# Two alternating buffers for the windowed-attention output sum, with the GpSimd hi/lo splits of it rescheduled

A Trainium2 kernel in raw Bass, reviewed for correctness before it was run.

## The reference

~~~python
import math
import jax, jax.numpy as jnp
from jax import lax
import numpy as np
D_MODEL = 1024
BATCH = 1
SEQ = 512
DEPTH = 2
N_MIXERS = 2
N_A = (DEPTH + 1) // 2
N_B = DEPTH // 2
A_HEADS = 16
A_KV_HEADS = 4
A_GROUP = A_HEADS // A_KV_HEADS
A_HEAD_DIM = 64
A_QKV = A_HEADS * A_HEAD_DIM + 2 * A_KV_HEADS * A_HEAD_DIM
WINDOW = 128
BLK = 128
B_HEADS = 16
Q_LORA = 384
KV_LORA = 256
NOPE_DIM = 64
ROPE_DIM = 32
V_DIM = 64
B_IN = Q_LORA + KV_LORA + ROPE_DIM
ROPE_THETA = 10000.0
D_FF = int(math.ceil(8 * D_MODEL / 3 / 256) * 256)
EPS = 1e-6
NEG = -1e30
kernel_name = "hybrid_swa_sink_alibi_mla_swiglu_encoder"
def _rmsnorm(x, g):
    x32 = x.astype(jnp.float32)
    y = x32 * lax.rsqrt(jnp.mean(x32 * x32, axis=-1, keepdims=True) + EPS)
    return (y * g.astype(jnp.float32)).astype(x.dtype)
def _alibi_slopes(n):
    return jnp.asarray(2.0 ** (-8.0 * np.arange(1, n + 1) / n), dtype=jnp.float32)
def _band(t, nb):
    pad = [(0, 0), (BLK, BLK)] + [(0, 0)] * (t.ndim - 2)
    tp = jnp.pad(t, pad).reshape((t.shape[0], nb + 2, BLK) + t.shape[2:])
    return jnp.concatenate([tp[:, :-2], tp[:, 1:-1], tp[:, 2:]], axis=2)
def _windowed_gqa(h, pos, w_qkv, sink, w_o):
    B, S, _ = h.shape
    nb = S // BLK
    qkv = h @ w_qkv
    q, k, v = jnp.split(qkv, [A_HEADS * A_HEAD_DIM, A_HEADS * A_HEAD_DIM + A_KV_HEADS * A_HEAD_DIM], axis=-1)
    q = q.reshape(B, nb, BLK, A_KV_HEADS, A_GROUP, A_HEAD_DIM) * (A_HEAD_DIM ** -0.5)
    kb = _band(k.reshape(B, S, A_KV_HEADS, A_HEAD_DIM), nb)
    vb = _band(v.reshape(B, S, A_KV_HEADS, A_HEAD_DIM), nb)
    qi = jnp.arange(nb)[:, None] * BLK + jnp.arange(BLK)[None, :]
    ki = (jnp.arange(nb)[:, None] - 1) * BLK + jnp.arange(3 * BLK)[None, :]
    mask = (jnp.abs(qi[:, :, None] - ki[:, None, :]) <= WINDOW) & (ki >= 0)[:, None, :] & (ki < S)[:, None, :]
    qpos = pos.reshape(B, nb, BLK)
    kpos = _band(pos, nb)
    dist = jnp.abs(qpos[:, :, :, None] - kpos[:, :, None, :]).astype(jnp.float32)
    slopes = _alibi_slopes(A_HEADS).reshape(A_KV_HEADS, A_GROUP)
    scores = jnp.einsum('bnqkgd,bnskd->bnkgqs', q, kb).astype(jnp.float32)
    scores = scores - slopes[None, None, :, :, None, None] * dist[:, :, None, None]
    scores = jnp.where(mask[None, :, None, None], scores, NEG)
    sink_col = jnp.broadcast_to(sink.astype(jnp.float32).reshape(1, 1, A_KV_HEADS, A_GROUP, 1, 1),
                                scores.shape[:-1] + (1,))
    p = jax.nn.softmax(jnp.concatenate([scores, sink_col], axis=-1), axis=-1)[..., :-1]
    out = jnp.einsum('bnkgqs,bnskd->bnqkgd', p.astype(vb.dtype), vb)
    return out.reshape(B, S, A_HEADS * A_HEAD_DIM) @ w_o
def _rope(t, pos):
    half = ROPE_DIM // 2
    inv_freq = ROPE_THETA ** (-jnp.arange(half, dtype=jnp.float32) * 2.0 / ROPE_DIM)
    ang = pos.astype(jnp.float32)[:, :, None] * inv_freq[None, None, :]
    cos = jnp.cos(ang)[:, :, None, :]
    sin = jnp.sin(ang)[:, :, None, :]
    t32 = t.astype(jnp.float32)
    t1, t2 = t32[..., :half], t32[..., half:]
    return jnp.concatenate([t1 * cos - t2 * sin, t1 * sin + t2 * cos], axis=-1).astype(t.dtype)
def _mla(h, pos, w_in, g_q, g_kv, w_uq, w_ukv, w_o):
    B, S, _ = h.shape
    nb = S // BLK
    lat = h @ w_in
    cq, ckv, k_rope = jnp.split(lat, [Q_LORA, Q_LORA + KV_LORA], axis=-1)
    cq = _rmsnorm(cq, g_q)
    ckv = _rmsnorm(ckv, g_kv)
    q = (cq @ w_uq).reshape(B, S, B_HEADS, NOPE_DIM + ROPE_DIM)
    kv = (ckv @ w_ukv).reshape(B, S, B_HEADS, NOPE_DIM + V_DIM)
    q_nope, q_rope = q[..., :NOPE_DIM], q[..., NOPE_DIM:]
    k_nope, v = kv[..., :NOPE_DIM], kv[..., NOPE_DIM:]
    q_rope = _rope(q_rope, pos)
    k_rope = _rope(k_rope[:, :, None, :], pos)
    k = jnp.concatenate([k_nope, jnp.broadcast_to(k_rope, (B, S, B_HEADS, ROPE_DIM))], axis=-1)
    q = jnp.concatenate([q_nope, q_rope], axis=-1) * ((NOPE_DIM + ROPE_DIM) ** -0.5)
    qb = q.reshape(B, nb, BLK, B_HEADS, NOPE_DIM + ROPE_DIM).transpose(1, 0, 2, 3, 4)
    def attend(qblk):
        s = jnp.einsum('bqhd,bkhd->bhqk', qblk, k).astype(jnp.float32)
        p = jax.nn.softmax(s, axis=-1)
        return jnp.einsum('bhqk,bkhd->bqhd', p.astype(v.dtype), v)
    o = lax.map(attend, qb)
    o = o.transpose(1, 0, 2, 3, 4).reshape(B, S, B_HEADS * V_DIM)
    return o @ w_o
def _swiglu(h, w_gu, w_down):
    g, u = jnp.split(h @ w_gu, 2, axis=-1)
    return (jax.nn.silu(g) * u) @ w_down
def setup_inputs(seed: int = 0) -> dict:
    key = jax.random.key(seed)
    ks = jax.random.split(key, 20)
    def w(k, shape, fan_in):
        return jax.random.normal(k, shape, jnp.float32) * (fan_in ** -0.5)
    def gain(k, shape):
        return 1.0 + 0.02 * jax.random.normal(k, shape, jnp.float32)
    x = jax.random.normal(ks[0], (BATCH, SEQ, D_MODEL), jnp.float32)
    offset = jax.random.randint(ks[1], (BATCH, 1), 0, 1024, dtype=jnp.int32)
    positions = offset + jnp.arange(SEQ, dtype=jnp.int32)[None, :]
    return {
        "x": x,
        "positions": positions,
        "norm_mix": gain(ks[2], (DEPTH, D_MODEL)),
        "norm_ffn": gain(ks[3], (DEPTH, D_MODEL)),
        "a_w_qkv": w(ks[4], (N_A, D_MODEL, A_QKV), D_MODEL),
        "a_sink": 0.5 * jax.random.normal(ks[5], (N_A, A_HEADS), jnp.float32),
        "a_w_o": w(ks[6], (N_A, A_HEADS * A_HEAD_DIM, D_MODEL), A_HEADS * A_HEAD_DIM),
        "b_w_in": w(ks[7], (N_B, D_MODEL, B_IN), D_MODEL),
        "b_g_q": gain(ks[8], (N_B, Q_LORA)),
        "b_g_kv": gain(ks[9], (N_B, KV_LORA)),
        "b_w_uq": w(ks[10], (N_B, Q_LORA, B_HEADS * (NOPE_DIM + ROPE_DIM)), Q_LORA),
        "b_w_ukv": w(ks[11], (N_B, KV_LORA, B_HEADS * (NOPE_DIM + V_DIM)), KV_LORA),
        "b_w_o": w(ks[12], (N_B, B_HEADS * V_DIM, D_MODEL), B_HEADS * V_DIM),
        "ffn_w_gu": w(ks[13], (DEPTH, D_MODEL, 2 * D_FF), D_MODEL),
        "ffn_w_down": w(ks[14], (DEPTH, D_FF, D_MODEL), D_FF),
        "final_norm": gain(ks[15], (D_MODEL,)),
    }
def reference(x, positions, norm_mix, norm_ffn, a_w_qkv, a_sink, a_w_o, b_w_in, b_g_q, b_g_kv,
              b_w_uq, b_w_ukv, b_w_o, ffn_w_gu, ffn_w_down, final_norm):
    h = x
    for i in range(DEPTH):
        j = i // N_MIXERS
        hn = _rmsnorm(h, norm_mix[i])
        if i % N_MIXERS == 0:
            mix = _windowed_gqa(hn, positions, a_w_qkv[j], a_sink[j], a_w_o[j])
        else:
            mix = _mla(hn, positions, b_w_in[j], b_g_q[j], b_g_kv[j], b_w_uq[j], b_w_ukv[j], b_w_o[j])
        h = h + mix.astype(h.dtype)
        h = h + _swiglu(_rmsnorm(h, norm_ffn[i]), ffn_w_gu[i], ffn_w_down[i]).astype(h.dtype)
    return _rmsnorm(h, final_norm)
_drawn_inputs = setup_inputs
def setup_inputs(seed=0):
    import zlib
    import numpy as np
    out = dict(_drawn_inputs(seed))
    spreads = {}
    factors = {'norm_mix': 5.948,
     'norm_ffn': 2.866,
     'a_sink': 5.193,
     'b_g_q': 8.0,
     'b_g_kv': 8.0,
     'final_norm': 2.86}
    for name, (base, spread) in spreads.items():
        noise = np.random.default_rng([zlib.crc32(name.encode()), seed]).standard_normal(out[name].shape)
        drawn = base * np.exp(spread * noise) if base else spread * noise
        out[name] = __import__('jax').numpy.asarray(drawn.astype(out[name].dtype))
    for name, factor in factors.items():
        out[name] = (out[name] * factor).astype(out[name].dtype)
    return out
~~~

## The kernel before

This version passed the check below.

Parts that the change does not touch are left out, as marked.

~~~python
from contextlib import ExitStack
import numpy as np
import concourse.bass as bass
from concourse import mybir
F32 = mybir.dt.float32
F32R = mybir.dt.float32r
I32 = mybir.dt.int32
ALU = mybir.AluOpType
ACT = mybir.ActivationFunctionType
AX_X = mybir.AxisListType.X
P = 128
D = 1024
KD = D // P
T = 512
NT = T // P
HEADS = 16
GROUPS = 4
HG = HEADS // GROUPS
HD = 64
WINDOW = 128
QL, KVL, ROPE, NOPE = 384, 256, 32, 64
B_IN = QL + KVL + ROPE
QK = NOPE + ROPE
DFF = 2816
FB = DFF // P
HALF = FB // 2
EPS = 1e-6
MASKED = -1e36
SLOT = HALF * P
SA = 1 + 3 * P
C_K, C_V, C_Q, C_WOA = 0, 2, 4, 10
C_FFN0 = C_WOA + KD
C_FFN = 4 + 2 * KD
C_LAT = C_FFN0 + C_FFN
C_B = C_LAT + 4
C_WOB = C_B + 2 * GROUPS
C_FFN1 = C_WOB + KD
C_END = C_FFN1 + C_FFN
W_COLS = KD * P
W_DOWN = HALF * P
W_LAT = 2 * B_IN
W_UQ = QL // P * HG * QK
W_UKV = KVL // P * HG * 2 * HD
U_K, U_WOA = 0, 2
U_FFN0 = U_WOA + KD
U_B = U_FFN0 + C_FFN
U_WOB = U_B + 4 * GROUPS
U_FFN1 = U_WOB + KD
T_A = KD
A_KB = [(0, 2), (0, 3), (1, 3), (2, 2)]
A_T0 = [0, 2, 5, 8]
A_TG = 10
A_BLOCKS = GROUPS * NT
A_SCORE_BANKS = (0, 1, 2, 7)
# ... lines 55 to 58 left out
T_BPRE = T_A + A_TG * GROUPS
T_B = T_BPRE + 8
B_T = [[4, 5, 6, 7], [8, 9, 10, 11], [13, 14, 15, 17], [19, 20, 21, 22], [24, 25, 26, 27], [28, 29, 30, 31], [33, 34, 35, 37], [39, 40, 41, 42], [44, 45, 46, 47], [48, 49, 50, 51], [53, 54, 55, 57], [59, 60, 61, 62], [64, 65, 66, 67], [68, 69, 70, 71], [72, 73, 74, 75], [76, 77, 78, 79]]
B_Q = [[0, 1, 2, 3], [12, 16, 18, 23], [32, 36, 38, 43], [52, 56, 58, 63]]
T_FIN = T_B + 5 * HG * GROUPS
B_PROJ_Q = [[0, 1, 2, 3], [8, 9, 10, 11], [14, 16, 18, 19], [22, 24, 26, 27]]
B_PROJ_K = [[4, 6], [12, 13], [20, 21], [28, 29]]
B_PROJ_V = [[5, 7], [15, 17], [23, 25], [30, 31]]
B_FREED = [(1, 1), (1, 2), (1, 3), (1, 4), (0, 1), (0, 2), (0, 3), (0, 4), (1, 5), (1, 6), (1, 7), (1, 8), (0, 5), (0, 6), (1, 9), (0, 7), (1, 10), (0, 8), (1, 11), (1, 12), (0, 9), (0, 10), (1, 13), (0, 11), (1, 14), (0, 12), (1, 15), (1, 16), (0, 13), (0, 14), (0, 15), (0, 16)]
O_NORM0, O_A = 0, 1
O_NORM1 = O_A + 4 * GROUPS
O_B = O_NORM1 + 1
O_NORM3 = O_B + 2 * GROUPS
S_A = 16
S_B = S_A + 16 * GROUPS
INV_FREQ = np.float32(10000.0) ** (-np.arange(16, dtype=np.float32) * np.float32(2.0) / np.float32(32))
ROUND = 12582912.0
SLOPES = [float(np.float32(2.0 ** (-8.0 * (i + 1) / HEADS))) for i in range(HEADS)]
TAB_STEPS = 21
LRS_KV, LRS_Q = 6, 7
FFN_UNITS = FB - 2
UNITS_0 = HALF - 2
HK, HT = KD // 2, T // 2
QUART = HK * P
RAW_LAYER = FFN_UNITS + 2 * KD
def unit_of(layer, j):
    return FFN_UNITS * layer + j - 2
F_ORDER = list(range(2, HALF - 1)) + [0, 1] + list(range(HALF - 1, FB))
# ... lines 87 to 109 left out
def build(nc, x, positions, norm_mix, norm_ffn, a_w_qkv, a_sink, a_w_o, b_w_in, b_g_q, b_g_kv,
          b_w_uq, b_w_ukv, b_w_o, ffn_w_gu, ffn_w_down, final_norm, out):
    ctx = ExitStack()
    with ctx:
        place = {"at": (nc.sbuf_base + 63) // 64 * 64}
        top = nc.sbuf_usable_end
        def tile_at(name, shape, dtype, offset):
            size = 4 * int(np.prod(shape[1:]))
            assert offset + size <= top, (name, offset + size, top)
# ... lines 119 to 133 left out
        ot_lo = tile("ot_lo", [P, KD, T], F32R)
        scratch_size = 90 * 1024 + 512
        scratch = place["at"]
        place["at"] += scratch_size
        w_raw = [tile(f"w_raw{s}", [P, SLOT]) for s in range(2)]
        w_hi = [tile(f"w_hi{s}", [P, SLOT], F32R) for s in range(2)]
        w_lo = [tile(f"w_lo{s}", [P, SLOT], F32R) for s in range(2)]
        ident = tile("ident", [P, P])
        ones = tile("ones", [P, 2])
        rs_t = tile("rs_t", [P, T])
        rs_n = tile("rs_n", [P, 8])
        ms_n = tile("ms_n", [P, 3, 8])
        gains = tile("gains", [P, 4, KD, 1])
        g_q = tile("g_q", [P, QL // P])
        g_kv = tile("g_kv", [P, KVL // P])
        minus_sink = tile("minus_sink", [P, HEADS])
        q_gain = tile("q_gain", [P, HEADS // 2])
        sink_in = tile("sink_in", [P, HEADS])
        stat = tile("stat", [P, 3, 8])
        sums_n = tile("sums_n", [P, 8])
        lat_stat = tile("lat_stat", [P, 4, 8])
        q_scale = tile("q_scale", [P, NT])
        cos_n = tile("cos_n", [P, NT, ROPE])
        sin_n = tile("sin_n", [P, NT, ROPE])
        x_start = ot_start - 2 * 4 * KD * T
        w_start = scratch + scratch_size
        (x_n,) = region(ot_start, [("x_n", [P, NT, D], F32)])
        (gain_rows,) = region(scratch, [("gain_rows", [KD, P], F32)])
        (x_sq,) = region(scratch + 4 * 1024, [("x_sq", [P, NT, D], F32)])
        (q_tmp, aq_hi, aq_lo, ks_hi, ks_lo, kx_hi, kx_lo, s_a, apt_hi, apt_lo, av, oa_tmp, oa_sum,
         spare_hi, spare_lo) = \
            region(scratch, [
                ("q_tmp", [P, 2, T], F32), ("aq_hi", [P, 2, 2, T], F32R), ("aq_lo", [P, 2, 2, T], F32R),
                ("ks_hi", [P, 2, T], F32R), ("ks_lo", [P, 2, T], F32R),
                ("kx_hi", [P, 2, T], F32R), ("kx_lo", [P, 2, T], F32R),
                ("s_a", [P, 2, HG, SA], F32),
                ("apt_hi", [P, 2, 3, T], F32R), ("apt_lo", [P, 2, 3, T], F32R),
                ("av", [P, NT, GROUPS, 2 * HD], F32R), ("oa_tmp", [P, 2 * P], F32), ("oa_sum", [P, 2 * P], F32),
                ("spare_hi", [P, W_COLS], F32R), ("spare_lo", [P, W_COLS], F32R)])
        near = [tile_at(f"near{qb}", [P, 3 * P], F32, scratch + scratch_size + qb * 4 * SLOT + 4 * W_COLS)[0]
                for qb in range(NT)]
        (k_f,) = region(scratch + 36 * 1024, [("k_f", [P, 2, T], F32)])
        q_raw0, q_raw1, q_hi0, q_hi1, q_lo0, q_lo1 = region(scratch + 49184, [
            ("q_raw0", [P, W_COLS], F32), ("q_raw1", [P, W_COLS], F32),
            ("q_hi0", [P, W_COLS], F32R), ("q_hi1", [P, W_COLS], F32R),
            ("q_lo0", [P, W_COLS], F32R), ("q_lo1", [P, W_COLS], F32R)])
        q01_raw, q01_hi, q01_lo = (q_raw0, q_raw1), (q_hi0, q_hi1), (q_lo0, q_lo1)
        pos_k, pos_q, dist_i = region(ot_start + 16 * 1024, [
            ("pos_k", [P, T], I32), ("pos_q", [P, NT], I32), ("dist_i", [P, NT, 3 * P], I32)])
        pos_r, pos_f, inv_f, ang, turns, turns_hi, half_sin = region(scratch + 44 * 1024, [
            ("pos_r", [P, NT], I32), ("pos_f", [P, NT], F32), ("inv_f", [P, 16], F32), ("ang", [P, NT, 16], F32),
            ("turns", [P, NT, 16], F32), ("turns_hi", [P, NT, 16], F32), ("half_sin", [P, NT, 16], F32)])
        f_hi, f_lo, gate_up, gate_s, t_lo, raw_0, m1_u3 = region(ot_start, [
            ("f_hi", [P, HALF, T], F32R), ("f_lo", [P, HALF, T], F32R),
            ("gate_up", [P, 2, T], F32), ("gate_s", [P, T], F32),
            ("t_lo", [P, 4, HK, HT], F32R), ("raw_0", [P, 4 * QUART], F32), ("m1_u3", [P, T], F32)])
        gate_t, hid = gate_up[:, 0, :], gate_up[:, 1, :]
        (u2_m5,) = region(scratch + 46208, [("u2_m5", [P, T], F32)])
        t_hi, raw_1, s12 = region(scratch + 63488, [
            ("t_hi", [P, 4, HK, HT], F32R), ("raw_1", [P, 4 * QUART], F32), ("s12", [P, 2 * QUART], F32)])
        (s43,) = region(scratch + 48 * 1024, [("s43", [P, 2 * QUART], F32)])
        s_pair = (s43, s12)
        g1_hi, g1_lo = region(w_start, [("g1_hi", [P, 2 * QUART], F32R), ("g1_lo", [P, 2 * QUART], F32R)])
        (s_last,) = region(scratch + 54 * 1024, [("s_last", [P, 2 * QUART], F32)])
        (xg_b,) = region(scratch, [("xg_b", [P, 2, T], F32)])
        xg_pair = ((m1_u3[:], u2_m5[:]), (xg_b[:, 0, :], xg_b[:, 1, :]))
        t_sums = [t[:].rearrange("p (i n) -> p i n", i=4) for t in (s12, s_last)]
        raw_slot = (raw_0, raw_1)
        sq1, ss1, h_fin, g_fin = region(scratch + 48 * 1024, [
            ("sq1", [P, 2, T], F32), ("ss1", [P, T], F32),
            ("h_fin", [P, 2, T], F32), ("g_fin", [P, KD, P], F32)])
        (out_n,) = region(x_start, [("out_n", [P, NT, D], F32)])
        bq_hi, bq_lo, bk_hi, bk_lo = region(x_start, [
            ("bq_hi", [P, HG, T], F32R), ("bq_lo", [P, HG, T], F32R),
            ("bk_hi", [P, HG, T], F32R), ("bk_lo", [P, HG, T], F32R)])
        cq_hi, cq_lo, ckv_hi, ckv_lo, q_n, bv, o_tmp, o_sum, s_b, bpt_hi, bpt_lo, rope_a = region(scratch, [
            ("cq_hi", [P, QL // P, T], F32R), ("cq_lo", [P, QL // P, T], F32R),
            ("ckv_hi", [P, KVL // P, T], F32R), ("ckv_lo", [P, KVL // P, T], F32R),
# ... lines 212 to 219 left out
        banks = [ctx.enter_context(nc.psum_tensor(f"bank{i}", [P, T], F32)) for i in range(8)]
        lat_banks = [banks[b] for b in (0, 1, 2, 0, 1, 2, 2, 5)]
        first_q_banks = [banks[b] for b in (3, 6, 7, 1)]
        def sem(name):
            return ctx.enter_context(nc.semaphore(name))
# ... lines 225 to 351 left out
        G_HI = (w_hi[0][:, 0:2 * QUART], g1_hi[:], w_hi[1][:, 0:QUART], g3_hi)
        G_LO = (w_lo[0][:, 0:2 * QUART], g1_lo[:], w_lo[1][:, 0:QUART], g3_lo)
# ... lines 354 to 357 left out
        GROUPS_DONE = (1, 2, 4, 3)
# ... lines 359 to 374 left out
        K_ORDER = [6, 7, 4, 5, 0, 1, 2, 3]
        LAST = KD - 1
        T_HALVES = (slice(0, T // 2), slice(T // 2, T))
        OUT_HALVES = (slice(0, D // 2), slice(D // 2, D))
        LAST_BANKS, LAST_TURNS = (7, 6), (4, 2)
        late_sums = (banks[0][:, 0:4], banks[1][:, 0:4])
        K_HALVES = ((slice(W_COLS // 2, W_COLS), slice(0, W_COLS // 2)),
                    (slice(0, W_COLS // 2), slice(W_COLS // 2, W_COLS)))
        K_ROUNDS = ((slice(W_COLS // 2, W_COLS * 3 // 4), slice(W_COLS * 3 // 4, W_COLS), slice(0, W_COLS // 2)),
                    K_HALVES[1])
        X_BANKS = ((0, 1, 2, 3), (4, 5, 2, 3))
        K_BANKS = ((6, 7), (0, 1))
# ... lines 387 to 504 left out
        def _(pool):
# ... lines 506 to 556 left out
            def a_sink_column(b):
                pool.tensor_copy(s_a[:, b % 2, :, 0:1],
                                 minus_sink[:, b // NT * HG:(b // NT + 1) * HG].unsqueeze(2)).then_inc(sinkcol_ready, 1)
            pool.wait_ge(near_p, 3 * NT)
            pool.wait_ge(vec_consts, 2)
            pool.wait_ge(ks_ready, 2)
            a_sink_column(0)
            a_sink_column(1)
            def a_w_lo(c2, s):
                pool.wait_ge(w_hi_ready, 2 * c2 + s + 1)
                pool.wait_ge(w_ready, 2 * c2 + s)
                pool.tensor_tensor(w_lo[s][:, 0:W_COLS], w_raw[s][:, 0:W_COLS], f(w_hi[s][:, 0:W_COLS]), ALU.subtract)                     .then_inc(w_ready, 1)
            def a_last_w_lo(half):
                if half == 0:
                    pool.wait_ge(w_hi_ready, C_WOA + 2)
                    pool.wait_ge(w_ready, C_WOA + 1)
                cols = slice(half * W_COLS // 2, (half + 1) * W_COLS // 2)
                ins = pool.tensor_tensor(w_lo[1][:, cols], w_raw[1][:, cols], f(w_hi[1][:, cols]), ALU.subtract)
                if half:
                    ins.then_inc(w_ready, 1)
            def a_normalise(b, hd):
                u = 4 * b + hd
                if hd % 2 == 0:
                    pool.wait_ge(rsum_ready, u + 2)
                view = s_a[:, b % 2, hd, 1:1 + a_keys(b)[1] * P]
                pool.tensor_scalar(view, view, stat[:, 2, u % 8:u % 8 + 1], 1.0, ALU.mult, ALU.mult).then_inc(p_ready, 1)
            oa_sum_q = oa_sum[:].rearrange("p (a q) -> p a q", a=2)
            ot_lo_q = ot_lo[:].rearrange("p (g a) (n q) -> p g a n q", a=2, n=NT)
            ot_hi_q = ot_hi[:].rearrange("p (g a) (n q) -> p g a n q", a=2, n=NT)
            def a_o_split(b):
                pool.wait_ge(oa_read, b + 1)
                hi = ot_hi_q[:, b // NT, :, b % NT, :]
                pool.tensor_scalar(hi, oa_sum_q, 1.0, 1.0, ALU.mult, ALU.mult).then_inc(oa_rounded, 1)
                pool.wait_ge(oa_rounded, b + 1)
                pool.tensor_tensor(ot_lo_q[:, b // NT, :, b % NT, :], oa_sum_q, f(hi), ALU.subtract).then_inc(o_free, 1)
            def third_hi(c0):
                c = c0 + 2
                pool.wait_ge(w_in[0], landed(c // 2))
                pool.wait_ge(w_hi_ready, c)
                if c0 == C_WOA:
                    pool.wait_ge(w_used, C_Q + 1)
                else:
                    pool.wait_ge(proj_done, B_PROJ_Q[3][3] + 1)
                pool.tensor_scalar(third_block[c0][0], w_raw[0][:, 0:W_COLS], 1.0, 1.0, ALU.mult, ALU.mult) \
                    .then_inc(w_hi_ready, 1)
            for b in range(A_BLOCKS):
                g, n = divmod(b, NT)
                if n == 0:
                    if b >= 3:
                        a_o_split(b - 3)
                    a_normalise(b, 0)
                    a_normalise(b, 1)
                    if b == 0:
                        pool.wait_ge(w_in[0], 16 * (C_Q // 2) + 16)
                        pool.tensor_scalar(spare_hi[:], w_raw[0][:, 0:W_COLS], 1.0, 1.0, ALU.mult, ALU.mult) \
                            .then_inc(w_hi_ready, 1)
                    a_normalise(b, 2)
                    a_normalise(b, 3)
                    if b + 2 < A_BLOCKS:
                        a_sink_column(b + 2)
                    if g == GROUPS - 1:
                        a_last_w_lo(0)
                    elif g:
                        a_w_lo(C_Q // 2 + g, 1)
                elif n == 1:
                    a_normalise(b, 0)
                    a_normalise(b, 1)
                    a_normalise(b, 2)
                    a_normalise(b, 3)
                    if b >= 3:
                        a_o_split(b - 3)
                    if b + 2 < A_BLOCKS:
                        a_sink_column(b + 2)
                elif n == 2:
                    a_normalise(b, 0)
                    a_normalise(b, 1)
                    a_normalise(b, 2)
                    a_normalise(b, 3)
                    if b >= 3:
                        a_o_split(b - 3)
                    if g < GROUPS - 1:
                        a_w_lo(C_Q // 2 + g + 1, 0)
                    else:
                        a_last_w_lo(1)
                    if b + 2 < A_BLOCKS:
                        a_sink_column(b + 2)
                else:
                    a_normalise(b, 0)
                    a_normalise(b, 1)
                    a_normalise(b, 2)
                    a_normalise(b, 3)
                    if b + 2 < A_BLOCKS:
                        a_sink_column(b + 2)
                    if b >= 3:
                        a_o_split(b - 3)
                if b == 0:
                    w_split_hi(C_Q // 2, 1, W_COLS)
            a_o_split(A_BLOCKS - 3)
            third_hi(C_WOA)
            a_o_split(A_BLOCKS - 2)
            def wo_phase(n, c0):
                w_split_hi((c0 + 3) // 2, 1, W_COLS)
                for m in range(KD):
                    if m > 1:
                        w_split_hi((c0 + m + 2) // 2, m % 2, W_COLS)
                    sum_squares(n, m, m % 2, first=m == 0)
            def down_hi(layer, c0, half, m):
# ... lines 664 to 696 left out
            def early_split_hi(c0, s):
                pool.wait_ge(w_in[s], landed(c0 // 2 + 1))
                pool.wait_ge(w_used, c0)
                pool.tensor_scalar(early_hi[s], w_raw[s][:, 0:W_COLS], 1.0, 1.0, ALU.mult, ALU.mult).then_inc(w_hi_ready, 1)
            def ffn_half(layer, half, n, mid=None):
                c0 = (C_FFN0, C_FFN1)[layer]
# ... lines 703 to 786 left out
            def o_split(pair):
                pool.wait_ge(o_read, 2 * pair + 2)
                pool.tensor_scalar(ot_hi[:, pair, :], o_sum[:], 1.0, 1.0, ALU.mult, ALU.mult).then_inc(o_rounded, 1)
                pool.wait_ge(o_rounded, pair + 1)
                pool.tensor_tensor(ot_lo[:, pair, :], o_sum[:], f(ot_hi[:, pair, :]), ALU.subtract).then_inc(o_free, 1)
            def b_w_rest(g, s):
                c2 = C_B // 2 + g
# ... lines 794 to 865 left out
            pool.wait_ge(w_ready, C_WOB + 2)
            pool.tensor_tensor(lo, w_raw[0][:, 0:W_COLS], f(hi), ALU.subtract).then_inc(w_ready, 1)
            wo_phase(norms[3], C_WOB)
            ffn_half(1, 0, None)
            ffn_half(1, 1, norms[4])
        @block.scalar
        def _(act):
# ... lines 873 to 890 left out
            def x_high(half, pos):
                act.wait_ge(pt_done, 4 * half + pos // 2 + 1)
                k, src = x_part(half, pos)
                act.activation(x_hi[:, k, T_HALVES[half]], src, ACT.Copy, scale=gains[:, 0, k, :]).then_inc(half_hi, 1)
            def take_h(half, j):
                act.wait_ge(half_lo, 8 * half + 2 * j + 2)
                ks, src = x_pair(half, j)
                act.activation(h[:, ks, T_HALVES[half]], src, ACT.Copy).then_inc(h_act, 1)
            act.activation(lat_stat[:, 0, 1:2], sums_n[:, 1:2], ACT.Square)
            x_square(0)
# ... lines 901 to 921 left out
            for m in range(2):
                act.wait_ge(k_f_ready, m + 1)
                act.activation(ks_hi[:, m, :], k_f[:, m, :], ACT.Copy).then_inc(kp_hi_ready, GROUPS)
            def a_q_hi(m):
                act.wait_ge(q_tmp_ready, m + 1)
                if m >= 4:
                    act.wait_ge(s_done, 16 * (m // 2 - 1))
                act.activation(aq_hi[:, m // 2 % 2, m % 2, :], q_tmp[:, m % 2, :], ACT.Copy).then_inc(q_hi_ready, 1)
            def a_v_hi(t):
                if t < NT - 1:
# ... lines 932 to 934 left out
                bank = banks[6 - t % 2][:, t // 2 * GROUPS * HD:(t // 2 + 1) * GROUPS * HD]
                act.activation(av[:, t, :, 0:HD], bank.rearrange("p (g d) -> p g d", g=GROUPS), ACT.Copy,
                               scale=rs_n[:, 2 * t:2 * t + 1]).then_inc(v_hi_ready, 1)
            def a_exp(b, hd):
# ... lines 939 to 941 left out
                act.wait_ge(a_read, u + 1)
                view = s_a[:, b % 2, hd, 0:1 + a_keys(b)[1] * P]
                act.activation(view, view, ACT.Exp, scale=-1.0, bias=stat[:, 0, u % 8:u % 8 + 1],
                               accum_out=stat[:, 1, u % 8:u % 8 + 1]).then_inc(exp_ready, 1)
            def a_pt_hi(b, i):
                unit = a_unit(b, i)
                act.wait_ge(pt_done, unit + 1)
                if i == 0 and b >= 2:
                    act.wait_ge(o_done, b - 1)
                act.activation(apt_hi[:, b % 2, i, :], banks[3 + unit % 2][:], ACT.Copy).then_inc(pt_hi_ready, 1)
            def a_w_hi(c2, s):
                act.wait_ge(w_in[s], 16 * c2 + 16)
                act.wait_ge(w_used, 2 * c2 + s - 1)
                act.wait_ge(w_hi_ready, 2 * c2 + s)
                act.activation(w_hi[s][:, 0:W_COLS], w_raw[s][:, 0:W_COLS], ACT.Copy).then_inc(w_hi_ready, 1)
            def a_o_shift(b):
                act.wait_ge(o_done, b + 1)
                if b:
                    act.wait_ge(oa_read, b)
                act.activation(oa_tmp[0:HD, :], banks[5][HD:P, 0:2 * P], ACT.Copy)
                act.activation(oa_tmp[HD:P, :], banks[5][0:HD, 2 * P:4 * P], ACT.Copy).then_inc(o_hi_ready, 1)
            oa_sum_q = oa_sum[:].rearrange("p (a q) -> p a q", a=2)
            def a_o_hi(b):
                act.wait_ge(oa_read, b + 1)
                act.activation(ot_hi_q[:, b // NT, :, b % NT, :], oa_sum_q, ACT.Copy).then_inc(oa_rounded, 1)
            ot_hi_q = ot_hi[:].rearrange("p (g a) (n q) -> p g a n q", a=2, n=NT)
            act.wait_ge(rs_n_ready, 1)
            a_q_hi(0)
            a_q_hi(1)
            a_v_hi(0)
            a_exp(0, 0)
            a_exp(0, 1)
            a_v_hi(1)
            a_exp(0, 2)
            a_exp(0, 3)
            a_v_hi(2)
            a_v_hi(3)
            for b in range(1, A_BLOCKS):
                g, n = divmod(b, NT)
                if n == 0:
                    if b >= 3:
                        a_o_shift(b - 3)
                    if g:
                        a_q_hi(2 * g + 1)
                        a_w_hi(C_Q // 2 + g, 1)
                    a_pt_hi(b - 1, 0)
# ... lines 988 to 1032 left out
            def scaled(n, p):
# ... lines 1034 to 1037 left out
                act.activation(b1, h[:, p, :], ACT.Copy, scale=gains[:, n.gain, p, :])
                act.activation(b2, h[:, HK + p, :], ACT.Copy, scale=gains[:, n.gain, HK + p, :]).then_inc(xg_ready, 1)
            def t_high(n, p):
                act.wait_ge(t4_ready, 4 * (n.number // 2) + p + 1)
                act.activation(t_hi[:, :, p, :], t_sums[p % 2], ACT.Copy).then_inc(t_hi_ready, 1)
            def wo_phase(n):
                for m in range(KD):
# ... lines 1045 to 1050 left out
            def group_hi(layer, j, g):
# ... lines 1052 to 1067 left out
                else:
                    act.wait_ge(m_done, 7 * (u - 1) + (2, 4, 6, 7)[g])
                act.activation(G_HI[g], group_raw(u, r, g), ACT.Copy).then_inc(g_hi_ready, 1)
            def take_product(layer, j, which):
                u = unit_of(layer, j)
# ... lines 1073 to 1075 left out
                dst = (m1_u3[:, 0:HT], u2_m5[:, HT:T], u2_m5[:, 0:HT], m1_u3[:, HT:T])[which]
                act.activation(dst, banks[3 * (u % 2) + (0, 1, 0, 0)[which]][:, 0:HT], ACT.Copy).then_inc(m_read, 1)
            def silu(layer, j):
                if j < 2:
# ... lines 1080 to 1083 left out
            def f_high(layer, j):
                if j < 2:
                    act.wait_ge(proj_free, (U_FFN0, U_FFN1)[layer] + 2 + 2 * j)
                else:
                    act.wait_ge(hid_ready, unit_of(layer, j) + 1)
                act.activation(f_hi[:, j % HALF, :], hidden_to(layer, j)[:], ACT.Copy).then_inc(f_hi_ready, 1)
            def ffn_half(layer, half, n):
                j0, j1 = HALF * half, HALF * (half + 1)
# ... lines 1092 to 1142 left out
            def lat_copy(t):
                if t < NT - 1:
                    act.wait_ge(lat_done, t + 1)
                else:
                    act.wait_ge(w_used, C_LAT + 4)
                act.activation(lat[:, t, 0:QL], banks[2 * t][:, 0:QL], ACT.Copy).then_inc(lat_q_ready, 1)
            def lat_square(t):
                act.wait_ge(lat_q_ready, t + 1)
# ... lines 1151 to 1154 left out
            def b_pt_hi(unit, src, dst, scale):
                wait(act, pt_done, unit + 1)
                act.activation(dst, src, ACT.Copy, scale=scale).then_inc(pt_hi_ready, 1)
            def cq_high(half):
                for b in range(QL // P):
# ... lines 1160 to 1191 left out
            def b_q_hi(g, hd):
                u = T_B + B_Q[g][hd]
                act.wait_ge(pt_done, u + 1)
                act.activation(bq_hi[0:QK, hd, :], banks[3 + u % 2][0:QK, :], ACT.Copy).then_inc(pt_hi_ready, 1)
            bv_v = bv[:].rearrange("p t n d -> p (t n d)").rearrange("p (x c d) -> p x c d", c=4, d=HD)
            def b_v_hi(g, i):
# ... lines 1198 to 1209 left out
            act.wait_ge(krope_turned, 1)
            act.activation(krope_t[NOPE:QK, :], banks[0][0:ROPE, :], ACT.Copy).then_inc(krope_copied, 1)
            b_q_out(0, NT - 1)
            act.wait_ge(krope_copied, 1)
            act.activation(bk_hi[NOPE:QK, 0, :], krope_t[NOPE:QK, :], ACT.Copy).then_inc(krope_hi, 1)
            def krope_copy(hd):
                act.activation(bk_hi[NOPE:QK, hd, :], krope_t[NOPE:QK, :], ACT.Copy).then_inc(krope_hi, 1)
            def expo(hd, qb):
                u = HG * hd + qb
# ... lines 1219 to 1223 left out
            def pt_hi(hd, i):
                u = T_B + B_T[hd][i]
                act.wait_ge(pt_done, u + 1)
                act.activation(bpt_hi[:, hd % 2, i, :], banks[3 + u % 2][:], ACT.Copy).then_inc(pt_hi_ready, 1)
            def o_shift(hd):
                act.wait_ge(o_done, 4 * GROUPS + hd + 1)
                if hd >= 2:
                    act.wait_ge(o_read, hd - 1)
                here, there = (slice(hd % 2 * HD, (hd % 2 + 1) * HD), slice((1 - hd % 2) * HD, (2 - hd % 2) * HD))
                act.activation(o_tmp[here, :], banks[5][there, :], ACT.Copy).then_inc(o_hi_ready, 1)
            def o_hi(pair):
                act.wait_ge(o_read, 2 * pair + 2)
                act.activation(ot_hi[:, pair, :], o_sum[:], ACT.Copy).then_inc(o_rounded, 1)
            b_k_hi(0, 0)
            b_q_hi(0, 0)
# ... lines 1239 to 1377 left out
        def _(pe):
# ... lines 1379 to 1397 left out
            def wo_part(c0, u0, s, ks, mark=False):
# ... lines 1399 to 1401 left out
                if ks[-1] < KD - 1:
                    pe.wait_ge(o_free, O_B + ks[-1] + 1)
                for k in ks:
                    wh, wl = w_block(s, P, k)
# ... lines 1406 to 1415 left out
            def spread(n):
                pe.wait_ge(rs_n_ready, n.number + 1)
                if n.o_index:
                    pe.wait_ge(o_free, n.o_index)
                for t in range(NT):
                    last = pe.transpose(banks[5][:, t * P:(t + 1) * P],
# ... lines 1422 to 1522 left out
            def a_v(t):
                if t == 0:
                    pe.wait_ge(proj_free, 1)
                if t == 1:
                    pe.wait_ge(o_free, O_NORM0 + 1)
                if t >= 2:
                    pe.wait_ge(v_ready, t - 1)
# ... lines 1530 to 1578 left out
            def a_values(b, i):
                k0, nk = a_keys(b)
                pe.wait_ge(pt_free, a_unit(b, i) + 1)
                if i == 0:
                    if b:
                        pe.wait_ge(oa_read, b)
                    else:
                        pe.wait_ge(o_free, O_A)
                        pe.wait_ge(v_ready, NT)
                v = av[:, k0 + i, b // NT, :]
# ... lines 1589 to 1606 left out
            def a_wo_step(m, k):
                if k == 0:
# ... lines 1609 to 1611 left out
                    else:
                        pe.wait_ge(a_read, 4 * A_BLOCKS)
                pe.wait_ge(o_free, O_A + NT * (k // 2 + 1))
                wh, wl = w_block(m, P, k)
                product(banks[6 + m][:], wh, wl, ot_hi[:, k, :], ot_lo[:, k, :], k == 0, False)
# ... lines 1617 to 1686 left out
            def wo_phase(c0, u0, o_count, early):
# ... lines 1688 to 1698 left out
                else:
                    pe.wait_ge(oa_rounded, A_BLOCKS)
                for s in range(2):
                    for k in ks:
                        wh, wl = w_block(s, P, k)
                        pe.matmul(banks[6 + s][:], wl, ot_hi[:, k, :], start=False, stop=False)
                        pe.matmul(banks[6 + s][:], wh, ot_hi[:, k, :], start=False, stop=False)
                pe.wait_ge(o_free, o_count)
                for s in range(2):
                    for k in ks:
# ... lines 1709 to 1987 left out
            def values(hd, i, mark=False):
# ... lines 1989 to 1992 left out
                if i == 0:
                    if hd:
                        pe.wait_ge(o_read, hd)
                    else:
                        pe.wait_ge(o_free, O_B)
                first = pe.matmul(banks[5][:], bv[:, i, n, :], bpt_lo[:, n % 2, i, :], start=i == 0, stop=False)
                if mark:
# ... lines 2000 to 2210 left out
        def _(dve):
# ... lines 2212 to 2254 left out
            def take_rs_t(n):
                dve.wait_ge(rs_spread, {0: 1, 1: 2, 3: 3}[n.number])
                dve.tensor_copy(rs_t[:], banks[5][:]).then_inc(o_free, 1)
                dve.wait_ge(o_free, n.o_index + 1)
            dve.memset(ones[:], 1.0).then_inc(vec_consts, 1)
            for i in range(HEADS):
# ... lines 2261 to 2311 left out
            for m in range(2):
                dve.wait_ge(k_f_ready, m + 1)
                dve.wait_ge(kp_hi_ready, GROUPS * (m + 1))
                dve.tensor_tensor(ks_lo[:, m, :], k_f[:, m, :], f(ks_hi[:, m, :]), ALU.subtract).then_inc(ks_ready, 1)
            near_distance(2)
            dve.wait_ge(near_in, 3 * 16)
# ... lines 2318 to 2320 left out
            def a_q_out(m):
                if m < 2:
                    dve.wait_ge(q01_used, m + 1)
                else:
                    dve.wait_ge(w_used, C_Q + m - 1)
                    dve.wait_ge(q_ready, m - 1)
                dve.scalar_tensor_tensor(q_tmp[:, m % 2, :], banks[3 + m if m < 2 else 6][:], q_gain[:, m:m + 1], rs_t[:],
                                         ALU.mult, ALU.mult).then_inc(q_tmp_ready, 1)
            def a_q_lo(m):
                dve.wait_ge(q_hi_ready, m + 1)
                g = m // 2 % 2
                dve.tensor_tensor(aq_lo[:, g, m % 2, :], q_tmp[:, m % 2, :], f(aq_hi[:, g, m % 2, :]), ALU.subtract) \
                    .then_inc(q_ready, 1)
            def a_v_lo(t):
                dve.wait_ge(v_hi_ready, t + 1)
                bank = banks[6 - t % 2][:, t // 2 * GROUPS * HD:(t // 2 + 1) * GROUPS * HD]
                dve.scalar_tensor_tensor(av[:, t, :, HD:2 * HD], bank.rearrange("p (g d) -> p g d", g=GROUPS),
                                         rs_n[:, 2 * t:2 * t + 1], f(av[:, t, :, 0:HD]), ALU.mult, ALU.subtract) \
                    .then_inc(v_ready, 1)
            def a_max(b, hd):
                g, u = b // NT, 4 * b + hd
                w = a_keys(b)[1] * P
                if b < NT and hd == 0:
                    dve.wait_ge(near_p, NT + 2 * b + 2)
                dve.wait_ge(s_done, u + 1)
                dve.tensor_tensor_reduce(s_a[:, b % 2, hd, 1:1 + w], near[b % NT][:, 0:w],
                                         banks[A_SCORE_BANKS[hd]][:, 0:w], -SLOPES[4 * g + hd],
                                         minus_sink[:, 4 * g + hd:4 * g + hd + 1], ALU.add, ALU.min,
                                         stat[:, 0, u % 8:u % 8 + 1]).then_inc(a_read, 1)
            def a_invert(b, i):
                u = 4 * b + 2 * i
                dve.wait_ge(exp_ready, u + 2)
                dve.reciprocal(stat[:, 2, u % 8:u % 8 + 2], stat[:, 1, u % 8:u % 8 + 2]).then_inc(rsum_ready, 2)
            def a_pt_lo(b, i):
                unit = a_unit(b, i)
                dve.wait_ge(pt_hi_ready, unit - T_A + 1)
                dve.tensor_tensor(apt_lo[:, b % 2, i, :], banks[3 + unit % 2][:], f(apt_hi[:, b % 2, i, :]),
                                  ALU.subtract).then_inc(pt_free, 1)
            def a_o_add(b):
                dve.wait_ge(o_hi_ready, b + 1)
                if b:
                    dve.wait_ge(o_free, O_A + b)
                dve.tensor_tensor(oa_sum[0:HD, :], banks[5][0:HD, 0:2 * P], oa_tmp[0:HD, :], ALU.add)
                dve.tensor_tensor(oa_sum[HD:P, :], banks[5][HD:P, 2 * P:4 * P], oa_tmp[HD:P, :], ALU.add) \
                    .then_inc(oa_read, 1)
            def a_o_lo(b):
                dve.wait_ge(oa_rounded, b + 1)
                dve.tensor_tensor(ot_lo_q[:, b // NT, :, b % NT, :], oa_sum_q, f(ot_hi_q[:, b // NT, :, b % NT, :]),
                                  ALU.subtract).then_inc(o_free, 1)
            oa_sum_q = oa_sum[:].rearrange("p (a q) -> p a q", a=2)
            ot_lo_q = ot_lo[:].rearrange("p (g a) (n q) -> p g a n q", a=2, n=NT)
            ot_hi_q = ot_hi[:].rearrange("p (g a) (n q) -> p g a n q", a=2, n=NT)
            a_q_out(0)
            near_distance(3)
            a_q_lo(0)
            a_q_out(1)
            a_q_lo(1)
            a_v_lo(0)
            a_max(0, 0)
            a_max(0, 1)
            a_max(0, 2)
            a_max(0, 3)
            a_invert(0, 0)
            a_v_lo(1)
            a_invert(0, 1)
            dve.wait_ge(w_hi_ready, C_Q + 1)
            dve.tensor_tensor(spare_lo[:], w_raw[0][:, 0:W_COLS], f(spare_hi[:]), ALU.subtract).then_inc(w_ready, 1)
            a_v_lo(2)
            a_v_lo(3)
            w_split_lo(C_Q // 2, 1, W_COLS)
            for b in range(1, A_BLOCKS):
                g, n = divmod(b, NT)
# ... lines 2393 to 2452 left out
            hi, lo = third_block[C_WOA]
            dve.tensor_tensor(lo, w_raw[0][:, 0:W_COLS], f(hi), ALU.subtract).then_inc(w_ready, 1)
            a_o_add(A_BLOCKS - 1)
            a_o_lo(A_BLOCKS - 1)
# ... lines 2457 to 2502 left out
            def early_split_lo(c0, s):
                dve.wait_ge(w_hi_ready, c0 + s + 3)
                dve.tensor_tensor(early_lo[s], w_raw[s][:, 0:W_COLS], f(early_hi[s]), ALU.subtract).then_inc(w_ready, 1)
            def down_lo(layer, c0, half, m):
                b, r, cols = down_block(c0, half, m), raw_down(layer, half, m), W_DOWN
# ... lines 2508 to 2721 left out
            def lat_copy(t):
# ... lines 2723 to 2726 left out
                dve.tensor_copy(lat[:, t, QL:B_IN], banks[2 * t + 1][:, 0:B_IN - QL]).then_inc(lat_kv_ready, 1)
            def b_pt_lo(unit, src, dst, hi, gain):
                wait(dve, pt_hi_ready, unit - T_A + 1)
                dve.scalar_tensor_tensor(dst, src, gain, f(hi), ALU.mult, ALU.subtract).then_inc(pt_free, 1)
            def cq_low(half):
                for b in range(QL // P):
# ... lines 2733 to 2825 left out
            def o_add(hd):
                dve.wait_ge(o_hi_ready, 4 * GROUPS + hd + 1)
                if hd >= 2:
                    dve.wait_ge(o_free, O_B + hd // 2)
                rows = slice(hd % 2 * HD, (hd % 2 + 1) * HD)
                dve.tensor_tensor(o_sum[rows, :], banks[5][rows, :], o_tmp[rows, :], ALU.add).then_inc(o_read, 1)
            def o_lo(pair):
                dve.wait_ge(o_rounded, pair + 1)
                dve.tensor_tensor(ot_lo[:, pair, :], o_sum[:], f(ot_hi[:, pair, :]), ALU.subtract).then_inc(o_free, 1)
            def b_w_lo(g, s, part):
                cols = W_COLS if g == GROUPS else (W_UQ, W_UKV)[s]
# ... lines 2837 to 2993 left out
_INS = ["x", "positions", "norm_mix", "norm_ffn", "a_w_qkv", "a_sink", "a_w_o", "b_w_in", "b_g_q", "b_g_kv",
        "b_w_uq", "b_w_ukv", "b_w_o", "ffn_w_gu", "ffn_w_down", "final_norm"]
def kernel(**inputs):
# ... lines 2997 to 3000 left out
    for name in _INS:
        a = np.ascontiguousarray(inputs[name])
        arrays[f"in_{name}"] = a
        args.append(nc.dram_tensor(f"in_{name}", a.shape, mybir.dt.from_np(a.dtype), kind="ExternalInput").ap())
    args.append(nc.dram_tensor("out_0", (1, T, D), F32, kind="ExternalOutput").ap())
# ... lines 3006 to 3009 left out
~~~

## The change

The sum of the two output halves of each windowed-attention block gets a second buffer, `oa_odd`, in an unused slot tail, so that VectorE can form block b while the split of block b-1 is still pending. `a_o_add` therefore waits only for the split of block b-2. The GpSimd splits move behind the softmax normalisations that gate the transposes, and the split that used to run in each `n == 1` block moves into the following block. The aim is to take the output split off the critical path of the attention loop.

~~~diff
--- before.py
+++ after.py
@@ -159,20 +159,22 @@
         w_start = scratch + scratch_size
         (x_n,) = region(ot_start, [("x_n", [P, NT, D], F32)])
         (gain_rows,) = region(scratch, [("gain_rows", [KD, P], F32)])
         (x_sq,) = region(scratch + 4 * 1024, [("x_sq", [P, NT, D], F32)])
-        (q_tmp, aq_hi, aq_lo, ks_hi, ks_lo, kx_hi, kx_lo, s_a, apt_hi, apt_lo, av, oa_tmp, oa_sum,
+        (q_tmp, aq_hi, aq_lo, ks_hi, ks_lo, kx_hi, kx_lo, s_a, apt_hi, apt_lo, av, oa_tmp, oa_even,
          spare_hi, spare_lo) = \
             region(scratch, [
                 ("q_tmp", [P, 2, T], F32), ("aq_hi", [P, 2, 2, T], F32R), ("aq_lo", [P, 2, 2, T], F32R),
                 ("ks_hi", [P, 2, T], F32R), ("ks_lo", [P, 2, T], F32R),
                 ("kx_hi", [P, 2, T], F32R), ("kx_lo", [P, 2, T], F32R),
                 ("s_a", [P, 2, HG, SA], F32),
                 ("apt_hi", [P, 2, 3, T], F32R), ("apt_lo", [P, 2, 3, T], F32R),
-                ("av", [P, NT, GROUPS, 2 * HD], F32R), ("oa_tmp", [P, 2 * P], F32), ("oa_sum", [P, 2 * P], F32),
+                ("av", [P, NT, GROUPS, 2 * HD], F32R), ("oa_tmp", [P, 2 * P], F32), ("oa_even", [P, 2 * P], F32),
                 ("spare_hi", [P, W_COLS], F32R), ("spare_lo", [P, W_COLS], F32R)])
         near = [tile_at(f"near{qb}", [P, 3 * P], F32, scratch + scratch_size + qb * 4 * SLOT + 4 * W_COLS)[0]
                 for qb in range(NT)]
+        oa_odd, _ = tile_at("oa_odd", [P, 2 * P], F32, scratch + scratch_size + 4 * 4 * SLOT + 4 * W_COLS)
+        oa_sum = (oa_even, oa_odd)
         (k_f,) = region(scratch + 36 * 1024, [("k_f", [P, 2, T], F32)])
         q_raw0, q_raw1, q_hi0, q_hi1, q_lo0, q_lo1 = region(scratch + 49184, [
             ("q_raw0", [P, W_COLS], F32), ("q_raw1", [P, W_COLS], F32),
             ("q_hi0", [P, W_COLS], F32R), ("q_hi1", [P, W_COLS], F32R),
@@ -579,17 +581,17 @@
                 if hd % 2 == 0:
                     pool.wait_ge(rsum_ready, u + 2)
                 view = s_a[:, b % 2, hd, 1:1 + a_keys(b)[1] * P]
                 pool.tensor_scalar(view, view, stat[:, 2, u % 8:u % 8 + 1], 1.0, ALU.mult, ALU.mult).then_inc(p_ready, 1)
-            oa_sum_q = oa_sum[:].rearrange("p (a q) -> p a q", a=2)
+            oa_sum_q = [t[:].rearrange("p (a q) -> p a q", a=2) for t in oa_sum]
             ot_lo_q = ot_lo[:].rearrange("p (g a) (n q) -> p g a n q", a=2, n=NT)
             ot_hi_q = ot_hi[:].rearrange("p (g a) (n q) -> p g a n q", a=2, n=NT)
             def a_o_split(b):
                 pool.wait_ge(oa_read, b + 1)
                 hi = ot_hi_q[:, b // NT, :, b % NT, :]
-                pool.tensor_scalar(hi, oa_sum_q, 1.0, 1.0, ALU.mult, ALU.mult).then_inc(oa_rounded, 1)
+                pool.tensor_scalar(hi, oa_sum_q[b % 2], 1.0, 1.0, ALU.mult, ALU.mult).then_inc(oa_rounded, 1)
                 pool.wait_ge(oa_rounded, b + 1)
-                pool.tensor_tensor(ot_lo_q[:, b // NT, :, b % NT, :], oa_sum_q, f(hi), ALU.subtract).then_inc(o_free, 1)
+                pool.tensor_tensor(ot_lo_q[:, b // NT, :, b % NT, :], oa_sum_q[b % 2], f(hi), ALU.subtract).then_inc(o_free, 1)
             def third_hi(c0):
                 c = c0 + 2
                 pool.wait_ge(w_in[0], landed(c // 2))
                 pool.wait_ge(w_hi_ready, c)
@@ -601,12 +603,12 @@
                     .then_inc(w_hi_ready, 1)
             for b in range(A_BLOCKS):
                 g, n = divmod(b, NT)
                 if n == 0:
+                    a_normalise(b, 0)
+                    a_normalise(b, 1)
                     if b >= 3:
                         a_o_split(b - 3)
-                    a_normalise(b, 0)
-                    a_normalise(b, 1)
                     if b == 0:
                         pool.wait_ge(w_in[0], 16 * (C_Q // 2) + 16)
                         pool.tensor_scalar(spare_hi[:], w_raw[0][:, 0:W_COLS], 1.0, 1.0, ALU.mult, ALU.mult) \
                             .then_inc(w_hi_ready, 1)
@@ -622,15 +624,15 @@
                     a_normalise(b, 0)
                     a_normalise(b, 1)
                     a_normalise(b, 2)
                     a_normalise(b, 3)
-                    if b >= 3:
-                        a_o_split(b - 3)
                     if b + 2 < A_BLOCKS:
                         a_sink_column(b + 2)
                 elif n == 2:
                     a_normalise(b, 0)
                     a_normalise(b, 1)
+                    if b >= 4:
+                        a_o_split(b - 4)
                     a_normalise(b, 2)
                     a_normalise(b, 3)
                     if b >= 3:
                         a_o_split(b - 3)
@@ -959,12 +961,12 @@
                 if b:
                     act.wait_ge(oa_read, b)
                 act.activation(oa_tmp[0:HD, :], banks[5][HD:P, 0:2 * P], ACT.Copy)
                 act.activation(oa_tmp[HD:P, :], banks[5][0:HD, 2 * P:4 * P], ACT.Copy).then_inc(o_hi_ready, 1)
-            oa_sum_q = oa_sum[:].rearrange("p (a q) -> p a q", a=2)
+            oa_sum_q = [t[:].rearrange("p (a q) -> p a q", a=2) for t in oa_sum]
             def a_o_hi(b):
                 act.wait_ge(oa_read, b + 1)
-                act.activation(ot_hi_q[:, b // NT, :, b % NT, :], oa_sum_q, ACT.Copy).then_inc(oa_rounded, 1)
+                act.activation(ot_hi_q[:, b // NT, :, b % NT, :], oa_sum_q[b % 2], ACT.Copy).then_inc(oa_rounded, 1)
             ot_hi_q = ot_hi[:].rearrange("p (g a) (n q) -> p g a n q", a=2, n=NT)
             act.wait_ge(rs_n_ready, 1)
             a_q_hi(0)
             a_q_hi(1)
@@ -2357,18 +2359,18 @@
                 dve.tensor_tensor(apt_lo[:, b % 2, i, :], banks[3 + unit % 2][:], f(apt_hi[:, b % 2, i, :]),
                                   ALU.subtract).then_inc(pt_free, 1)
             def a_o_add(b):
                 dve.wait_ge(o_hi_ready, b + 1)
-                if b:
-                    dve.wait_ge(o_free, O_A + b)
-                dve.tensor_tensor(oa_sum[0:HD, :], banks[5][0:HD, 0:2 * P], oa_tmp[0:HD, :], ALU.add)
-                dve.tensor_tensor(oa_sum[HD:P, :], banks[5][HD:P, 2 * P:4 * P], oa_tmp[HD:P, :], ALU.add) \
+                if b > 1:
+                    dve.wait_ge(o_free, O_A + b - 1)
+                dve.tensor_tensor(oa_sum[b % 2][0:HD, :], banks[5][0:HD, 0:2 * P], oa_tmp[0:HD, :], ALU.add)
+                dve.tensor_tensor(oa_sum[b % 2][HD:P, :], banks[5][HD:P, 2 * P:4 * P], oa_tmp[HD:P, :], ALU.add) \
                     .then_inc(oa_read, 1)
             def a_o_lo(b):
                 dve.wait_ge(oa_rounded, b + 1)
-                dve.tensor_tensor(ot_lo_q[:, b // NT, :, b % NT, :], oa_sum_q, f(ot_hi_q[:, b // NT, :, b % NT, :]),
+                dve.tensor_tensor(ot_lo_q[:, b // NT, :, b % NT, :], oa_sum_q[b % 2], f(ot_hi_q[:, b // NT, :, b % NT, :]),
                                   ALU.subtract).then_inc(o_free, 1)
-            oa_sum_q = oa_sum[:].rearrange("p (a q) -> p a q", a=2)
+            oa_sum_q = [t[:].rearrange("p (a q) -> p a q", a=2) for t in oa_sum]
             ot_lo_q = ot_lo[:].rearrange("p (g a) (n q) -> p g a n q", a=2, n=NT)
             ot_hi_q = ot_hi[:].rearrange("p (g a) (n q) -> p g a n q", a=2, n=NT)
             a_q_out(0)
             near_distance(3)
~~~

## The check

The check is the build for the chip, then a run in the instruction-level simulator with its race detector on. The run must end, and the outputs must be finite and agree with the reference within bounds. The ways it can end:

A. it passes
B. a data race: two accesses to the same memory (SBUF, PSUM or DRAM) that nothing orders, a PSUM bank conflict among them
C. a semaphore race: a wait that different increments can meet, or an increment or clear that is not ordered with a wait and can change what the wait sees
D. deadlock or hang: instructions wait on each other for ever, whether the build finds the cycle, the simulator stops, or the run times out
E. NaN or inf turns up in an output or on the way
F. wrong values: finite, but they differ from the reference by more than the check allows
G. a read of memory that was never written or still holds another tile's data, or an access out of bounds
H. the build refuses the kernel: no space, an operand or instruction that the hardware rules do not allow, or a check of the builder such as low-precision accumulation
I. the chip stops the program with an error

## The review, before the run

**Placement of `oa_odd`.** `SLOT` is 1408 floats and `W_COLS` is 1024, so each slot has a tail of 384 floats (1536 bytes). `near0..3` use the tails of `w_raw[0]`, `w_raw[1]`, `w_hi[0]` and `w_hi[1]`. Index 4 is the tail of `w_lo[0]`, and 256 floats fit. The visible attention-phase splits write only `[:, 0:W_COLS]` of `w_lo`. The full-width `W_DOWN` writes come in the FFN, after PE has waited for the attention output. Safe.

**Trips of the split.** The old code ran `a_o_split(b - 3)` for b = 3..15, then 13 and 14. The new code gives:
- b=3: 0; b=4: 1; b=5: none; b=6: 2 and 3; b=7: 4; b=8: 5
- b=9: none; b=10: 6 and 7; b=11: 8; b=12: 9
- b=13: none; b=14: 10 and 11; b=15: 12; then 13 and 14

Each block appears once and in order.

**Buffer reuse.** `a_o_add(b)` waits for `o_free >= O_A + b - 1`, which is b. One increment comes from the first norm, so b-1 splits (0..b-2) are done. Block b-2 was the last user of the same parity, and blocks 0 and 1 need no wait. Safe. `oa_tmp` and bank 5 are still guarded by `oa_read`.

**Deadlock.** Each new `a_o_add` wait names an earlier GpSimd instruction than the old one did. For example, `a_o_add(4)` needed split 3 at the end of block 6 and now needs split 2 in the middle of it. PE's `O_A + NT * (k // 2 + 1)` thresholds depend on splits 3, 7 and 11, which keep their places at the end of the `n == 2` blocks. No new cycle.

**`oa_rounded`, the least trusted place.** GpSimd increments it for blocks 0..14. The last block is done elsewhere: VectorE runs `a_o_lo(A_BLOCKS - 1)`, and its hi half is ScalarE's `a_o_hi`, which increments the same semaphore. Inside `a_o_split(14)`, GpSimd writes hi, increments, and then runs `pool.wait_ge(oa_rounded, b + 1)`, a wait for 15, before it reads hi back.

ScalarE's increment for block 15 follows only `oa_read >= 16`, from `a_o_add(15)`. Before the change that add waited for `o_free >= 16`, meaning splits 0..14 were complete, so ScalarE's increment was always the sixteenth. Now it waits for `o_free >= 15`, which covers only splits 0..13.

With 14 increments in, the fifteenth can come from GpSimd's hi(14) or from ScalarE's hi(15). GpSimd's wait for 15 can then be met by ScalarE while its own hi write is in flight, and the lo subtraction would read a stale `ot_hi`.

Looking for another edge:
- VectorE handles `third_block[C_WOA]` just before `a_o_add(15)`, but `third_hi(C_WOA)` sits before `a_o_split(14)` on GpSimd.
- PE's values for block 15 wait for `oa_read >= 15`, which says nothing about split 14.
- `a_o_shift(15)` waits only for `o_done` and `oa_read`.

None of these orders split 14 before `a_o_hi(15)`. Probable timing favours GpSimd, because VectorE still has a 1024-column subtraction to do, but timing is not an ordering. Elsewhere the code chains increments of shared semaphores across engines, as `third_hi` does with `pool.wait_ge(w_hi_ready, c)`. Here that chain came only from the wait that was relaxed.

**`o_free` at the end.** VectorE's lo(15) increment can now pass GpSimd's lo(14), but PE's visible final threshold, `O_A + 16`, needs both. `a_o_lo(15)` waits for `oa_rounded` 16 and PE's projection for `A_BLOCKS`, and each needs every increment. Safe.

**Shapes and numerics.** Both buffers are `[P, 2 * P]` fp32 with the same rearrangement, indexed by `b % 2` at every visible use. Both partition halves are written before a read. The arithmetic is unchanged.

A 7%, B 8%, C 79%, D 2%, E 0.5%, F 2%, G 1%, H 0.4%, I 0.1%.

Forecast: C

## The result

The version failed with a semaphore race.

~~~text
SemaphoreRace: Activation (I-2173) increments semaphore 111:oa_rounded from 15 to 16 and is not ordered after Pool (I-828)'s wait for it >= 15, which can be met by Pool (I-826) (incremented it to 15) and also by this update: on hardware the wait may pass after either.
~~~

## The repair

A later version passed the same check. Against the failing version:

~~~diff
--- before.py
+++ after.py
@@ -959,18 +959,19 @@
             def a_o_shift(b):
                 act.wait_ge(o_done, b + 1)
                 if b:
                     act.wait_ge(oa_read, b)
                 act.activation(oa_tmp[0:HD, :], banks[5][HD:P, 0:2 * P], ACT.Copy)
                 act.activation(oa_tmp[HD:P, :], banks[5][0:HD, 2 * P:4 * P], ACT.Copy).then_inc(o_hi_ready, 1)
             oa_sum_q = [t[:].rearrange("p (a q) -> p a q", a=2) for t in oa_sum]
             def a_o_hi(b):
                 act.wait_ge(oa_read, b + 1)
+                act.wait_ge(o_free, O_A + b)
                 act.activation(ot_hi_q[:, b // NT, :, b % NT, :], oa_sum_q[b % 2], ACT.Copy).then_inc(oa_rounded, 1)
             ot_hi_q = ot_hi[:].rearrange("p (g a) (n q) -> p g a n q", a=2, n=NT)
             act.wait_ge(rs_n_ready, 1)
             a_q_hi(0)
             a_q_hi(1)
             a_v_hi(0)
             a_exp(0, 0)
             a_exp(0, 1)
             a_v_hi(1)
~~~

## Why

**The fault.** `oa_rounded` has two writers. GpSimd's `a_o_split(b)` rounds the hi half of blocks 0 to 14, one increment each. ScalarE's `a_o_hi` supplies the sixteenth. Inside `a_o_split`, GpSimd increments and then executes `pool.wait_ge(oa_rounded, b + 1)`, so that the lo subtraction reads a finished hi half. For b = 14 that is a wait for 15. It means "hi(14) is done" only if ScalarE cannot increment first.

No line of `a_o_hi` stated that condition. ScalarE waited only for `act.wait_ge(oa_read, b + 1)`, which is 16 for block 15, so the order came through VectorE's `a_o_add(15)`. Before the change, that add ran behind `dve.wait_ge(o_free, O_A + b)`. With `O_A` = 1 this is 16: one increment from the first norm and fifteen from splits 0 to 14. The lo increment of split 14 follows GpSimd's wait for 15, so ScalarE's increment was ordered behind that wait.

The change made it `dve.wait_ge(o_free, O_A + b - 1)`, which is 15 and covers splits 0 to 13 only. That is the right threshold for the buffer: block 15 writes `oa_odd`, last used by block 13. It also removed the only visible edge from split 14 to ScalarE.

From a count of 14, GpSimd's hi(14) and ScalarE's hi(15) could now arrive in either order. Counting increments, the message's Pool update to 15 is hi(14) and the Activation update from 15 to 16 is hi(15). The simulated run took the benign order. The detector objected because ScalarE's increment could also have met the wait for 15.

**The repair.** One line does it: `act.wait_ge(o_free, O_A + b)` in `a_o_hi`. For b = 15 it waits for 16, which needs splits 0 to 14 complete. The only later windowed-attention increment of `o_free` visible here is VectorE's `a_o_lo(15)`. It waits for `oa_rounded` to reach 16 and so follows `a_o_hi(15)`; it cannot meet ScalarE's new wait early.

The path is now hi(14), GpSimd's wait for 15, lo(14), `o_free` at 16, ScalarE's hi(15). This is a real order, so it cures the fault and does not merely quiet the check. It closes no cycle in the visible code: the two waits inside `a_o_split(14)` are for `oa_read` at 15 and for GpSimd's own increment, neither of which depends on hi(15), and the repaired version ran to its end.

The edge now sits with the instruction that shares the counter. VectorE's add keeps its relaxed wait and the second buffer remains.

**Lines without a part in it.** The repair leaves untouched the placement of `oa_odd`, the `b % 2` indexing and the moved `a_o_split` and `a_normalise` calls, and that version passes. The tail with `a_o_split(A_BLOCKS - 2)` was not changed at all.

**Not settled.** The call site of `a_o_hi` is left out; that it serves only the last block follows from GpSimd's split calls and the message's count. Restoring the old wait for block 15 alone in `a_o_add` should also restore the order (not run). Whether the change or its repair saves time is not shown.

## On a chip

By the code, ScalarE's increment could release GpSimd's wait before hi(14) has completed on a chip too, though likely timing favours the benign order. If lo(14) then read stale `ot_hi`, the hi and lo halves would no longer add up to the sum and the output would be silently wrong. Nothing shown proves that stale read: the Trainium skill's GPSIMD page describes stale reads of partitions that a different core wrote, while here both instructions cover the same partitions.

## The review in hindsight

The review was right, in the letter and in the mechanism the tool reported. The deciding step was to list the writers of `oa_rounded` apart from the buffer question and then ask what had ordered the last one before the change. It worked the thresholds out with numbers: "Before the change that add waited for `o_free >= 16`", against `o_free >= 15` after it, "which covers only splits 0..13".

It then looked for a substitute edge in the third-block handling, in PE's wait for block 15 and in `a_o_shift(15)`, and found none. It also declined to accept the probable timing as an order. The count of splits per trip and the parity of the buffers, which it found safe, are borne out by the repaired version, which keeps both and passes.

No real flaw shows. Its remark that the chain "came only from the wait that was relaxed" agrees with the repair, which puts the missing edge back on ScalarE.

## What to carry to other kernels

When a second buffer lets a wait be relaxed, check what else that wait was ordering besides reuse of the buffer. For each semaphore with more than one incrementing engine, take every wait for a count and show that no increment other than those it stands for can make up that count. Do this above all for the last trip, where another engine takes over the work. If the order used to come through a third engine's wait, put an explicit wait in front of the increment that could overtake.
